# A change to a kernel

A Trainium2 kernel in raw Bass. Each change is traced through the code before it is run; then its result is given, and at the end why.

## The inputs

From the reference program:

~~~python
D_MODEL = 1024
BATCH = 1
SEQ = 256
DEPTH = 1
HEAD_DIM = 64
NSA_HEADS = 8
NSA_KV_HEADS = 2
NSA_GROUP = NSA_HEADS // NSA_KV_HEADS
SB_HEADS = 8
CMP_BLOCK = 32
CMP_STRIDE = 16
CMP_HIDDEN = HEAD_DIM
SEL_BLOCK = 64
SEL_TOPK = 16
WINDOW = 512
NSA_QBLOCK = 64
SB_QBLOCK = 128
N_BUCKETS = 32
MAX_DISTANCE = 128
D_FF = 4 * D_MODEL
EPS = 1e-6
FORCED_BONUS = 1e4
NEG_BLOCK = -1e9
NEG_LOGIT = -1e30
Q_A_W = NSA_HEADS * HEAD_DIM
KV_A_W = NSA_KV_HEADS * HEAD_DIM
GATE_A_W = NSA_HEADS * 3
SB_W = SB_HEADS * HEAD_DIM
IN_SPLITS = (Q_A_W, KV_A_W, KV_A_W, KV_A_W, KV_A_W, KV_A_W, KV_A_W, GATE_A_W, SB_W, SB_W, SB_W, D_MODEL, D_MODEL)
IN_WIDTH = Q_A_W + 6 * KV_A_W + GATE_A_W + 3 * SB_W + 2 * D_MODEL
MEM_LEN = 256
CHUNK = 128
SG_GROUPS = 8
SG_GROUP_DIM = 64
SG_WIDTH = SG_GROUPS * SG_GROUP_DIM
MLA_HEADS = 8
MLA_NOPE = 64
MLA_ROPE = 32
MLA_V = 64
MLA_QK = MLA_NOPE + MLA_ROPE
MLA_Q_RANK = 384
MLA_KV_RANK = 256
MLA_WIDTH = MLA_HEADS * MLA_V
MEM_HEADS = 4
COL_U = 0
def setup_inputs(seed=0):
    out = dict(first_inputs(seed))
    for name, value in second_inputs(seed + 1).items():
        if name != "x":
            out[name + "_2"] = value
    return out
def setup_inputs(seed=0):
    import zlib
    import numpy as np
    out = dict(_drawn_inputs(seed))
    spreads = {}
    factors = {'rel_bias': 3.27,
     'norm1_g': 8.0,
     'norm2_g': 5.325,
     'cmp_k_w1': 3.374,
     'cmp_k_w2': 3.211,
     'q_norm_g': 8.0,
     'k_norm_g': 8.0,
     'ffn1_norm_2': 2.901,
     'mix_norm_2': 2.846,
     'b_gate_2': 21.573,
     'sg_ln_g_2': 39.058,
     'sg_ln_b_2': 64.0,
     'mla_cq_norm_2': 8.0,
     'mla_ckv_norm_2': 8.0,
     'mla_q_norm_2': 8.0,
     'mla_k_norm_2': 8.0,
     'mem_norm_2': 8.0,
     'mem_q_norm_2': 8.0,
     'mem_k_norm_2': 8.0,
     'ffn2_norm_2': 10.623,
     'sg_b_2': 6.536}
    for name, (base, spread) in spreads.items():
        noise = np.random.default_rng([zlib.crc32(name.encode()), seed]).standard_normal(out[name].shape)
        drawn = base * np.exp(spread * noise) if base else spread * noise
        out[name] = __import__('jax').numpy.asarray(drawn.astype(out[name].dtype))
    for name, factor in factors.items():
        out[name] = (out[name] * factor).astype(out[name].dtype)
    return out
~~~

## The kernel

This version passes the check below. Parts that the changes do not touch are left out, as marked.

~~~python
from contextlib import ExitStack
import numpy as np
import concourse.bass as bass
from concourse import mybir
F32 = mybir.dt.float32
F32R = mybir.dt.float32r
I32 = mybir.dt.int32
ACT = mybir.ActivationFunctionType
ALU = mybir.AluOpType
AX = mybir.AxisListType
P = 128
T = 256
TT = T // P
D = 1024
KD = D // P
HD = 64
# ... lines 17 to 20 left out
N_CMP = 15
# ... lines 22 to 35 left out
ADA_EARLY = 16
ADA_SB = (0, 2, 2, 2, 1, 2, 0, 0)
ADA_IN_KEYS, ADA_BEFORE_SB, ADA_IN_NSA, ADA_IN_UP, ADA_IN_MIX = 2, 5, (1, 3), (0, 2, 4), (0, 1, 2, 5, 6)
ADA_NSA = ADA_BEFORE_SB + sum(ADA_SB) + ADA_RING
ADA_UP = ADA_NSA + len(ADA_IN_NSA)
ADA_MIX = ADA_UP + len(ADA_IN_UP)
FIRST_BANKS = {"vsb0": 0, "vsb1": 1, "vsw0": 2, "vsw1": 2, "kc": 3, "vc": 3, "kb0": 4, "kb1": 4, "kb2": 5, "kb3": 5,
# ... lines 43 to 48 stand in the diff
PI_2 = 0.0019350051879882812
PI_3 = float(np.float32(TWO_PI - PI_1 - PI_2))
PI_LIMIT = 3.1415925
C_QA, C_KC, C_VC, C_KS, C_VS, C_KW, C_VW, C_GA, C_QB, C_KB, C_VB, C_MA, C_MB = (
    0, 512, 640, 768, 896, 1024, 1152, 1280, 1304, 1816, 2328, 2840, 3864)
D_U, D_V, D_CQ, D_CKV, D_KR, D_QM, D_GATE = 0, 512, 1024, 1408, 1664, 1696, 2208
def span(first, n=P):
    return list(range(first, first + n))
def rot(cols):
    half = len(cols) // 2
    return cols[half:] + cols[:half]
# ... lines 60 to 63 left out
def stream_chunks():
    out = []
    def stationary(name, cols, rows):
        for r in rows:
            out.append((name, r, cols))
# ... lines 69 to 72 left out
    full = [span(k * P) for k in range(KD)]
# ... lines 74 to 80 left out
    stationary("w_in", span(C_GA), full)
    for c in (C_KS, C_KW):
        stationary("w_in", span(c), full)
    for b in range(4):
        stationary("w_in", span(b * HD, HD) + span((4 + b) * HD, HD), full)
# ... lines 86 to 88 left out
    for c in (C_MA, C_MB):
        for b in range(KD):
            stationary("w_in", span(c + b * P), full)
    for m in range(KD):
        if m == 0:
            stationary("w_up_sb", span(m * P), half)
            stationary("mem_w_kv_2", span(m // 2 * P), full)
        stationary("w_up_nsa", span(m * P), [span(b * HD, HD) + span((4 + b) * HD, HD) for b in range(4)])
        if m:
            stationary("w_up_sb", span(m * P), half)
        if m and m % 2 == 0:
            stationary("mem_w_kv_2", span(m // 2 * P), full)
    for m in range(KD):
        stationary("w_out", span(m * P), full)
    moving("mem_w_kv_2", 512, 512, KD)
    for m in range(KF):
        stationary("mlp_w1", span(m * P), full)
    for m in range(KD):
        stationary("mlp_w2", span(m * P), [span(k * P) for k in range(KF)])
    def swiglu(gu, down):
        for m in range(KF2):
            stationary(gu, span(m * P), full)
            stationary(gu, span(DFF2 + m * P), full)
# ... lines 112 to 114 left out
    for b in range(3):
        stationary("w_in_2", span(D_CQ + b * P), full)
    for b in range(2):
        stationary("w_in_2", span(D_CKV + b * P), full)
    stationary("w_in_2", 4 * span(D_KR, 32), full)
    for b in range(4):
        stationary("w_in_2", span(D_QM + b * P), full)
# ... lines 122 to 146 left out
VECTORS = [("norm1_g", 8), ("norm2_g", 8), ("ffn1_norm_2", 8), ("mix_norm_2", 8), ("ffn2_norm_2", 8),
# ... lines 148 to 151 left out
AT = {}
_n = 0
for _name, _k in VECTORS:
    AT[_name] = _n
    _n += _k
N_COLS = _n
# ... lines 158 to 276 left out
ROW_X, ROW_MEM, ROW_1, ROW_2, ROW_3, ROW_4 = range(6)
def build(nc, stream, ada, c_d, x_t, mem_t, cols_d, mats_d, buckets_d, table_d, pos_d, cmp_w2_d,
# ... lines 279 to 281 left out
    with ExitStack() as ctx:
        def sb(name, shape, dt=F32):
            return ctx.enter_context(nc.sbuf_tensor(name, shape, dt))
        def sem(name):
            return ctx.enter_context(nc.semaphore(name))
# ... lines 287 to 305 left out
        ada_acc = sb_split("ada_acc", [P, 2, D])
# ... lines 307 to 309 left out
        cols = sb("cols", [P, N_COLS])
        half_bias = sb("half_bias", [P, 24])
# ... lines 312 to 314 left out
        body = sb_split("body", [P, 64, T])
# ... lines 316 to 320 left out
        bias = shared[:, 16:24, :]
        attn_a, attn_b = shared[:, 24:28, :], shared[:, 28:32, :]
        attn_c = bias[:, 0:4, :]
        k_squares = bias[:, 4:8, :]
        mem_hi, mem_lo = shared[:, 4:12, :], bias
        attn_a_lo1, attn_b_lo1 = pair_k[:, 0:4, :], pair_q[:, 4:8, :]
        attn_a_lo2, attn_c_lo2 = pair_q[:, 0:4, :], bias[:, 4:8, :]
        cmp_sb = attn_a[0:CMP_ROWS, 0, :].rearrange("p (w c) -> p w c", w=2)
        cmp_w2 = attn_a[:, 1, :].rearrange("p (w c) -> p w c", w=2)
        gates, merged = wide[:, 0:24, :], wide[:, 24:32, :]
# ... lines 331 to 349 left out
        buckets, bias_line, sg_b = lines[0:33, 0:512], lines[0:8, 512:1024], lines[0:1, :]
# ... lines 351 to 357 left out
        ada_flat = flat(ada_acc[:, :, :])
# ... lines 359 to 369 left out
        row_squares = turned[:, :, :, :].rearrange("p a b c -> p (a b c)").rearrange("p (k t) -> p k t", t=T)
        pos_i = sb("pos_i", [P, T], I32)
        rope_n = row_squares[:, 0:4, :]
        rope = ada_ring[:, 0, :].rearrange("p (b t) -> p b t", t=T)
        sg_w = ada_ring[:, 1, :].rearrange("p (g t) -> p g t", t=P)
        sg_ln = ada_ring[:, 2, :].rearrange("p (w f) -> p w f", w=2)
# ... lines 376 to 382 stand in the diff
        slot_split_by_pool = sem("slot_split_by_pool")
        ada_full = [sem(f"ada_full{i}") for i in range(ADA_RING)]
        ada_early_full = [sem(f"ada_early_full{i}") for i in range(len(spare))]
        ada_summed = sem("ada_summed")
        bank_full = [sem(f"bank_full{b}") for b in range(8)]
        bank_free = [sem(f"bank_free{b}") for b in range(8)]
        loaded = {n: sem(f"loaded_{n}") for n in ("c", "x", "x_end", "mem", "mem_end", "mem_back", "cols", "mats", "bias_in", "small", "pos", "sg", "bias")}
# ... lines 390 to 396 stand in the diff
        row_squares_ready, row_rinv_ready = sem("row_squares_ready"), sem("row_rinv_ready")
        row_gathering, row_gathered = sem("row_gathering"), sem("row_gathered")
        rinv_ready, normed = sem("rinv_ready"), sem("normed")
        u_normed, u_rounded, u_ready = sem("u_normed"), sem("u_rounded"), sem("u_ready")
        mod_ready, half_bias_ready = sem("mod_ready"), sem("half_bias_ready")
        gate_t_ready, tanh_ready = sem("gate_t_ready"), sem("tanh_ready")
        cmp_tanh_ready, cmp_rinv_ready, cmp_k_ready = sem("cmp_tanh_ready"), sem("cmp_rinv_ready"), sem("cmp_k_ready")
        sb_log_ready, softplus_ready, sb_logits_ready = sem("sb_log_ready"), sem("softplus_ready"), sem("sb_logits_ready")
        logits_ready, weights_raw, weights_ready = sem("logits_ready"), sem("weights_raw"), sem("weights_ready")
        merged_raw, merged_rounded, merged_ready = sem("merged_raw"), sem("merged_rounded"), sem("merged_ready")
        silu_ready = sem("silu_ready")
        gate_scaled, half_copied = sem("gate_scaled"), sem("half_copied")
# ... lines 409 to 412 left out
        mask_rounded = sem("mask_rounded")
        lines_cleared = sem("lines_cleared")
        hidden_raw, hidden_rounded, hidden_ready = sem("hidden_raw"), sem("hidden_rounded"), sem("hidden_ready")
        latent_ready, k_pe_ready = sem("latent_ready"), sem("k_pe_ready")
        rope_angle_ready, rope_ready = sem("rope_angle_ready"), sem("rope_ready")
        sg_var_ready, sg_dev_ready, sg_ln_ready = sem("sg_var_ready"), sem("sg_dev_ready"), sem("sg_ln_ready")
        sg_ready = sem("sg_ready")
        branches_added = sem("branches_added")
        gelu_ready, raw_gate_ready = sem("gelu_ready"), sem("raw_gate_ready")
        ones_ready = sem("ones_ready")
        act_step, dve_step = sem("act_step"), sem("dve_step")
        def full(eng, name):
            b, k = where[name]
            eng.wait_ge(bank_full[b], k + 1)
# ... lines 427 to 431 left out
        nth_split = {n: q for q, n in enumerate(split_slots)}
        first_of_pool = nth_split[next(i for i, c in enumerate(stream_chunks()) if c[0] == "w_in" and c[2] == span(C_MB)) // SLOT]
# ... lines 434 to 437 left out
        def gathered_blocks(row):
            return KD - 3 if row in (ROW_1, ROW_3) else KD - 1
        slot_at = {"x_ss": 0, **{f"u{k}": 2 * k for k in range(KD)}}
# ... lines 441 to 446 left out
        def splitter(split):
            at = {"next": 0}
            def ahead(name, reach=HALVES):
                while at["next"] < len(split_slots) and split_slots[at["next"]] < slot_at[name] + reach:
                    split(at["next"], split_slots[at["next"]])
                    at["next"] += 1
            return ahead
        def bank(name):
            return psum[where[name][0]]
        def free(ins, name):
            ins.then_inc(bank_free[where[name][0]], 1)
        def mat(name):
            return mats[:, MAT[name], :]
        def col(name, i=0, rows=slice(0, P)):
            return cols[rows, AT[name] + i:AT[name] + i + 1]
        def chain(eng, s):
            n = [0]
            def step(ins):
                n[0] += 1
                ins.then_inc(s, 1)
                eng.wait_ge(s, n[0])
            return step
        def backwards(ap, last, n, by=1):
            (step, rows), *middle, (inner, _) = ap.ap
            return bass.AP(ap.tensor, ap.offset + last * inner, [[step, rows], *middle, [-by * inner, n]])
# ... lines 472 to 476 left out
        def _(sp):
# ... lines 478 to 487 left out
            for half, name in ((slice(0, 4), "x"), (slice(4, 8), "x_end")):
                sp.dma_start(x[:, half, :], x_t[:, half, :]).then_inc(loaded[name], 16)
            sp.dma_start(c_row, c_d).then_inc(loaded["c"], 16)
            sp.dma_start(cols[:, :], cols_d).then_inc(loaded["cols"], 16)
            sp.dma_start(buckets, buckets_d).then_inc(loaded["bias_in"], 16)
            sp.dma_start(table[:, :], table_d).then_inc(loaded["bias_in"], 16)
# ... lines 494 to 497 left out
            for k in range(RING // 2, KD):
                load_ada_early(k)
                if k + 1 == KD:
                    sp.dma_start(mats[:, 1:, :], mats_d[:, 1:, :]).then_inc(loaded["mats"], 16)
                for n in (2 * k, 2 * k + 1):
                    load_again(n)
                if k == KD // 2:
                    for half, name in ((slice(0, 4), "mem"), (slice(4, 8), "mem_end")):
                        sp.dma_start(mem_n[:, half, :], mem_t[:, half, :]).then_inc(loaded[name], 16)
            for n in range(FIRST_SLOTS, 3 * RING):
                load_again(n)
            sp.dma_start(cmp_w2, cmp_w2_d).then_inc(loaded["small"], 16)
            for e, rr in enumerate((LO, HI)):
                sp.dma_start(kc_ext.rearrange("p w h t -> p (w h) t")[rr, :, T - e:T - e + 32],
                             cmp_pos_d[rr, :].unsqueeze(1).to_broadcast([HD, 4, 32])).then_inc(loaded["small"], 16)
            sp.dma_start(pos_i[:, :], pos_d).then_inc(loaded["pos"], 16)
# ... lines 514 to 526 left out
        def _(pe):
            at = {"chunk": 0, "owed": 0, "squares": 0}
            def mm(out, lhs, rhs, start=False, stop=False):
                return nc.tensor.matmul(out, lhs, rhs, start=start, stop=stop, skip_group_check=True)
            def claim(name):
                b, k = where[name]
                if k:
                    pe.wait_ge(bank_free[b], k)
                return psum[b]
            def done(ins, name):
                ins.then_inc(bank_full[where[name][0]], 1)
                slot_at[name] = max(at["chunk"] - 1, 0) // SLOT
# ... lines 539 to 587 left out
            def project_first(name, rhs, rounded, ready, before, halfway=None):
                ps = claim(name)
                hi, lo = rhs
                chunk = at["chunk"]
# ... lines 592 to 604 left out
                done(ins, name)
            def project_first_two(names, rhs, rounded, ready, before, halfway=None):
                hi, lo = rhs
                ps, weights, chunks = [claim(n) for n in names], [], []
                for n in names:
                    chunks.append(at["chunk"])
                    slot_at[n] = chunks[-1] // SLOT
                    weights.append(take(KD))
                for part_of_k in (range(KD - 1), range(KD - 1, KD)):
                    for t, (w_hi, w_lo) in enumerate(weights):
# ... lines 615 to 621 left out
                for t, (w_hi, w_lo) in enumerate(weights):
# ... lines 623 to 630 left out
            def project_tokens(names, k, lhs, width, halfway=None, ready=None):
                ps = [claim(n) for n in names]
                hi, lo = lhs
                for i in range(k):
                    if halfway and i == k // 2:
                        halfway()
                    chunk = at["chunk"]
# ... lines 638 to 640 left out
                    for t in range(TT):
# ... lines 642 to 647 left out
                        if i == k - 1:
                            done(ins, names[t])
            def sum_squares(name, matrix, n=1):
                ps = claim("ss_" + name)
                for i in range(n):
                    q = at["squares"]
                    at["squares"] += 1
                    pe.wait_ge(squares_ready, q + 1)
                    ins = mm(ps[:, 0:T], mat(matrix), squares[:, q % SQ, :], i == 0, i == n - 1)
                done(ins, "ss_" + name)
            def sum_gathered(name, row):
                ps = claim(name)
                pe.wait_ge(row_gathered, row - ROW_1 + 1)
                n = gathered_blocks(row)
                mm(ps[:, 0:T], mat("ones"), row_squares[:, n - 1, :], True)
                for i in range(n, KD):
# ... lines 664 to 678 stand in the diff
                     bank(n)[:, 0:512 if n in ("vsb0", "vsb1") else T] for n in FIRST_BANKS}
            def opens(name):
                return name in ("vsb0", "vsb1", "vsw0", "kc", "kb0", "kb2", "qb0", "qb2")
            def first_tokens(names, k, w_hi, w_lo):
                for t, n in enumerate(names):
                    at_t = slice(t * P, (t + 1) * P)
# ... lines 685 to 687 left out
                    if k == KD - 1 and len(names) > 1 and n.startswith("vsb"):
                        done(ins, n)
# ... lines 690 to 694 left out
            def both_done(ins, k, a, b):
                if k == KD - 1:
                    ins.then_inc(bank_full[FIRST_BANKS[a]], 2)
                    slot_at[a] = slot_at[b] = (at["chunk"] - 1) // SLOT
            for n in FIRST_BANKS:
                if opens(n):
                    claim(n)
            for k in range(KD):
                chunk = at["chunk"]
                w_hi, w_lo = take(SLOT)
                pe.wait_ge(u_ready, ROW_X * KD + k + 1)
# ... lines 706 to 715 left out
                chunk = at["chunk"]
                w_hi, w_lo = take(SLOT)
                for i, (a, b) in enumerate((("kb0", "kb1"), ("kb2", "kb3"), ("qb0", "qb1"), ("qb2", "qb3"))):
# ... lines 719 to 727 left out
            ps = claim("mem_ss")
            pe.wait_ge(mem_summed, 3)
            done(mm(ps[:, 0:T], mat("ones"), mem_squares[:, 0, :], True, True), "mem_ss")
            project("kw", KD, u_parts)
            pe.wait_ge(loaded["mats"], 16)
# ... lines 733 to 736 left out
            pe.wait_ge(loaded["small"], 48)
            for w, n in enumerate("kv"):
# ... lines 739 to 742 left out
                ps = claim(name)
                for i in range(CMP_CHUNKS):
                    chunk = at["chunk"]
                    pair = take_plain()
                    for j in (2 * i, 2 * i + 1):
                        ins = mm(ps[0:CMP_ROWS, 0:HD], kc_windows[:, w, 2 * j:2 * j + 545:CMP_STRIDE],
                                 pair[:, j % 2 * HD:(j % 2 + 1) * HD], j == 0, j == 2 * CMP_CHUNKS - 1)
                    if i < CMP_CHUNKS - 1:
                        give_back(ins, chunk)
                done(ins, name)
            def cmp_turn():
                for w, n in enumerate("kv"):
# ... lines 755 to 881 left out
            pe.wait_ge(loaded["mem_back"], 32)
# ... lines 883 to 892 left out
            for m in range(KD):
                project(f"mix{m}", KD, (merged, merged_lo1), (lambda i: pe.wait_ge(merged_ready, i + 1)) if m == 0 else None)
# ... lines 895 to 1053 left out
        def _(pool):
# ... lines 1055 to 1058 left out
            at = {"q": first_of_pool, "gathered": 0}
# ... lines 1060 to 1067 left out
            pool.dma_start(bias_rows, bias_line).then_inc(bias_stored, 16)
# ... lines 1069 to 1071 left out
            pool.dma_start(bias, bass.AP(bias_rows.tensor, bias_rows.offset, [[1, P], [512, 8], [1, T]])
                           ).then_inc(loaded["bias"], 16)
# ... lines 1074 to 1079 left out
            pool.wait_ge(loaded["bias"], 16)
            for t, seen in enumerate((P // CMP_STRIDE - 1, N_CMP)):
                pool.tensor_copy(bias_cmp[:, :, t, 0:seen], backwards(bias, (seen - 1) * CMP_STRIDE, seen, CMP_STRIDE)).then_inc(lines_ready, 1)
# ... lines 1083 to 1090 left out
            def gather_squares(row, last, meanwhile=None):
                for i in range(1, gathered_blocks(row)):
                    split_slots_until(f"{last}{i}")
                    pool.wait_ge(row_squares_ready, row * KD + i + 1)
                    ins = pool.tensor_tensor(row_squares[:, i, :], row_squares[:, i - 1, :], row_squares[:, i, :], ALU.add)
                    if i < gathered_blocks(row) - 1:
                        at["gathered"] += 1
                        ins.then_inc(row_gathering, 1)
                        pool.wait_ge(row_gathering, at["gathered"])
                        if meanwhile:
                            meanwhile(i)
                ins.then_inc(row_gathered, 1)
                if meanwhile:
                    meanwhile(gathered_blocks(row) - 1)
# ... lines 1105 to 1107 left out
            pool.dma_start(R(mem_hi), mem_parts_kept[0]).then_inc(loaded["mem_back"], 16)
# ... lines 1109 to 1111 left out
            pool.dma_start(R(mem_lo), mem_parts_kept[1]).then_inc(loaded["mem_back"], 16)
            load_ada(ADA_UP, ADA_MIX)
            gather_squares(ROW_1, "mix", lambda i: load_ada(ADA_MIX + i - 1, ADA_MIX + i))
            split_slots_until("mem_v1")
            load_ada(ADA_MIX + gathered_blocks(ROW_1) - 1, 48 - ADA_EARLY)
            pool.wait_ge(ada_summed, 48)
            pool.dma_start(sg_w[:, :, :], sg_w_d).then_inc(loaded["sg"], 16)
            pool.dma_start(sg_ln[:, :, :], sg_ln_d).then_inc(loaded["sg"], 16)
            pool.memset(lines[:, :], 0.0).then_inc(lines_cleared, 1)
            pool.wait_ge(lines_cleared, 1)
            pool.dma_start(sg_b, sg_b_d).then_inc(loaded["sg"], 16)
            pool.wait_ge(loaded["sg"], 48)
            pool.affine_select(out=sg_w[:, :, :], in_=sg_w[:, :, :], compare_op=ALU.is_ge, fill=0.0, base=0,
                               pattern=[[0, 8], [1, P]], channel_multiplier=-1).then_inc(sg_w_ready, 1)
            for row, last in ((ROW_2, "w2_"), (ROW_3, "f1d"), (ROW_4, "mix2_")):
                gather_squares(row, last)
            split_slots_until("f2d7")
        @block.scalar
        def _(act):
            n_squares, n_rinv, n_row = [0], [0], [0]
            step = chain(act, act_step)
            a = nc.scalar.activation
            def round_slot(q, n):
# ... lines 1135 to 1137 left out
                a(R(slot_round(q)), slot_weights(n), ACT.Copy).then_inc(slot_rounded, 1)
            ahead = splitter(round_slot)
            def output(name, reach=HALVES):
                ahead(name, reach)
                full(act, name)
# ... lines 1143 to 1150 left out
            def inv_rms(name, width, last_reader):
# ... lines 1152 to 1154 left out
                free(a(log_ms[:, :], bank("ss_" + name)[:, 0:T], ACT.Ln, scale=1.0 / width, bias=col("eps")), "ss_" + name)
# ... lines 1156 to 1158 left out
                a(rinv[:, n % 2, :], log_ms[:, :], ACT.Exp, scale=-0.5).then_inc(rinv_ready, 1)
                act.wait_ge(rinv_ready, n + 1)
            def row_square(dst, src, ready=None):
                for i in range(KD):
                    if ready:
                        ready(i)
                    a(dst[:, i, :], src[:, i, :], ACT.Square).then_inc(row_squares_ready, 1)
            def row_inv(name, reach=HALVES):
                n_row[0] += 1
                output(name, reach)
                free(a(log_ms[:, :], bank(name)[:, 0:T], ACT.Ln, scale=1.0 / D, bias=col("eps")), name)
                evacuated(act, name)
                a(row_rinv[:, :], log_ms[:, :], ACT.Exp, scale=-0.5).then_inc(row_rinv_ready, 1)
                act.wait_ge(row_rinv_ready, n_row[0])
            def round_row(row, hi, lo):
                for i in range(KD):
                    act.wait_ge(u_normed, (row - (row > ROW_2)) * KD + i + 1)
# ... lines 1176 to 1183 stand in the diff
            def copy(dst, name, src=None, reach=HALVES, **kw):
                output(name, reach)
                free(a(dst, bank(name)[:, 0:T] if src is None else src, ACT.Copy, **kw), name)
            def spread_heads(dst, name):
                output(name)
                src = bank(name)[:, :].rearrange("p (b s d) -> p b s d", s=2, d=HD)
# ... lines 1190 to 1210 stand in the diff
                        a(mem_squares[:, i, :], mem_n[:, i, :], ACT.Square).then_inc(row_squares_ready, 1)
            act.wait_ge(zeros_ready, 3)
            for t in range(TT):
                output(f"vsw{t}")
            for t in range(TT):
                src = bank(f"vsw{t}")[:, t * T:(t + 1) * T].rearrange("p (r s d) -> p r s d", r=2, d=HD)
                a(vcat[:, t, :, 0, 0:HD], src[:, :, 0, :], ACT.Copy)
                free(a(vcat[:, t, :, 1, HD:P], src[:, :, 1, :], ACT.Copy), f"vsw{t}")
            for t in range(TT):
                spread_heads(pair_v[:, t, :, :], f"vsb{t}")
            for w, n in enumerate(("kc", "vc")):
                output(n)
                for h, own in enumerate((LO, HI)):
                    for e, rr in enumerate((LO, HI)):
                        ins = a(kc_ext[rr, w, h, 0:T - e], bank(n)[own, w * T + e:(w + 1) * T], ACT.Copy)
                free(ins, n)
            def key_blocks(first):
                for b in (first, first + 1):
                    output(f"kb{b}")
                    ps = bank(f"kb{b}")[:, b % 2 * T:(b % 2 + 1) * T]
                    a(pair_k[LO, 2 * b, :], ps[LO, :], ACT.Copy)
                    free(a(pair_k[HI, 2 * b + 1, :], ps[HI, :], ACT.Copy), f"kb{b}")
# ... lines 1233 to 1238 left out
            inv_rms("ks", HD, None)
            for b in range(4):
                square(f"qa{b}")
                inv_rms(f"qa{b - 1}" if b else "kw", HD, (lambda: taken((None, "ks", "kw", "qa0")[b])) if b else None)
                if b == 0:
                    round_row(ROW_MEM, mem_n, mem_n_lo)
            act.wait_ge(loaded["mats"], 16)
            a(ident_rounded[:, :], mat("ident"), ACT.Copy).then_inc(mask_rounded, 1)
            a(R(mat("not_before")), mat("not_before"), ACT.Copy).then_inc(mask_rounded, 1)
            for w, n in enumerate("kv"):
                copy(cmp_sb[:, w, :].rearrange("p (r c) -> p r c", r=2), f"cmp_hid_{n}",
                     bank(f"cmp_hid_{n}")[0:CMP_ROWS, 0:HD].unsqueeze(1).to_broadcast([CMP_ROWS, 2, HD]))
                if n == "k":
                    inv_rms("qa3", HD, lambda: taken("qa1"))
            def sb_log(h):
                output(f"sbz{h}")
                w = sbw[:, h % 2, :, :]
                step(a(w[:, 0, :], bank(f"sbz{h}")[:, 0:384], ACT.Abs))
                step(a(w[:, 0, :], w[:, 0, :], ACT.Exp, scale=-1.0))
                a(w[:, 1, :], w[:, 0, :], ACT.Ln, bias=1.0).then_inc(sb_log_ready, 1)
# ... lines 1259 to 1261 left out
            def exps(i, parts):
# ... lines 1263 to 1268 left out
                for k, (src, dst) in parts.items():
                    ins = a(dst, src, ACT.Exp, scale=-1.0 if i < 8 else 1.0, bias=stats[:, i % 2, 0, k:k + 1], accum_out=stats[:, i % 2, 1, k:k + 1])
                ins.then_inc(weights_raw, 1)
            def nsa_exp(i):
                w = nsa_weights[i % 2]
                at = [w[:, 0:128], w[:, 128:256], w[:, 256:512], w[:, 512:768], w[:, 768:768 + N_CMP], w[:, 784:784 + N_CMP]]
                exps(i, {k: (s, s) for k, s in enumerate(at)})
            act.wait_ge(mem_stored, 32)
            sb_log(0)
            for h in range(8):
                if h == 7:
                    nc.scalar.preload_act_table_set("exp_and_others")
                copy(gates[:, h, :], f"ma{h}", reach=HALVES if h else HALVES - 1)
                if h == 0:
                    nc.scalar.preload_act_table_set("exp_and_others")
                    for w, n in enumerate("kv"):
                        output(f"cmp_turn_{n}", HALVES - 1)
                        for s, rr in enumerate((LO, HI)):
                            ins = a(cmp_tanh[rr, w, 0:N_CMP], bank(f"cmp_turn_{n}")[rr, s * N_CMP:(s + 1) * N_CMP], ACT.Tanh, scale=0.5)
                        ins.then_inc(cmp_tanh_ready, 1)
                    output("ga_turn", HALVES - 1)
                    free(a(gate_tanh[:, :, :], bank("ga_turn")[:, 0:48].rearrange("p (t g) -> p t g", t=TT), ACT.Tanh, scale=0.5), "ga_turn")
                    nc.scalar.preload_act_table_set("natural_log_exp_and_others")
                if h == 1:
                    output("cmp_out_k")
                    a(cmp_k[:, 0, 0:N_CMP], bank("cmp_out_k")[:, 0:N_CMP], ACT.Copy)
# ... lines 1295 to 1298 left out
                    a(vcmp[0:N_CMP, 0, 0:HD], ps[0:N_CMP, 0:HD], ACT.Copy)
                    free(a(vcmp[0:N_CMP, 1, HD:P], ps[0:N_CMP, HD:P], ACT.Copy), "cmp_out_v")
                if h == 2:
                    output("ss_cmp")
                    free(a(cmp_k[:, 2, 0:N_CMP], bank("ss_cmp")[:, 0:N_CMP], ACT.Ln, scale=1.0 / HD, bias=col("eps")), "ss_cmp")
                    taken("ss_cmp")
                    a(cmp_k[:, 3, 0:N_CMP], cmp_k[:, 2, 0:N_CMP], ACT.Exp, scale=-0.5).then_inc(cmp_rinv_ready, 1)
# ... lines 1306 to 1310 left out
            for i in range(8):
                output(f"mb{i}")
                free(a(gates[:, 8 + i, :], bank(f"mb{i}")[:, 0:T], ACT.Tanh, scale=0.5), f"mb{i}")
                if i < 7:
                    nsa_exp(i + 1)
                for br, c in enumerate("sw"):
                    output(f"nsat{i}{c}")
                    ps = bank(f"nsat{i}{c}")
                    a(turned[:, i % 2, br, 0:384], ps[:, 0:384], ACT.Copy)
                    free(a(turned_c[0:N_CMP, i % 2, br, :], ps[0:N_CMP, 384:512], ACT.Copy), f"nsat{i}{c}")
                if i % 2 == 0:
                    taken(f"ma{i + 1}")
                    a(gates[:, i:i + 2, :], gates[:, i:i + 2, :], ACT.Tanh, scale=0.5).then_inc(tanh_ready, 1)
            def round_merged(before, lo, first=None, then=None):
                for m in range(KD):
# ... lines 1326 to 1330 left out
                    a(R(merged[:, m, :]), lo[:, m, :], ACT.Copy).then_inc(merged_rounded, 1)
# ... lines 1332 to 1335 left out
            def round_hidden(i):
                a(R(hidden[:, i, :]), hidden_lo[:, i, :], ACT.Copy).then_inc(hidden_rounded, 1)
            def memory_key_square(m):
                if m % 2 == 0:
                    square(f"mem_k{m // 2}")
            def memory_key_inv(m):
                b = m // 2
                if m % 2:
                    inv_rms(f"mem_k{b}", P, lambda: taken(f"mem_k{b - 2}" if b >= 2 else f"qa{b + 2}"))
            nc.scalar.preload_act_table_set("natural_log_exp_and_others")
# ... lines 1346 to 1352 stand in the diff
            def copy_half(dst, name):
                output(name)
                a(dst, bank(name)[:, T:2 * T], ACT.Copy).then_inc(half_copied, 1)
            for m in range(KF):
                output(f"w1_{m}")
                if m >= 2:
                    act.wait_ge(hidden_raw, m - 1)
# ... lines 1360 to 1368 left out
            def round_and_square(row, last, i, gain, after):
# ... lines 1370 to 1372 left out
                a(R(u[:, i, :]), x[:, i, :], ACT.Copy, scale=col(gain, i)).then_inc(u_rounded, 1)
                if after:
                    ahead(after)
                a(row_squares[:, i, :], x[:, i, :], ACT.Square).then_inc(row_squares_ready, 1)
            for i in range(KD):
                if i == 4:
                    nc.scalar.preload_act_table_set("natural_log_exp_and_others")
                round_and_square(ROW_2, "w2_", i, "ffn1_norm_2", None)
            row_inv("x2_ss")
            nc.scalar.preload_act_table_set("silu_and_others")
            def swiglu(p, before):
                for m in range(KF2):
# ... lines 1385 to 1394 left out
                    a(part[:, m % 2, :], part[:, m % 2, :], ACT.Silu).then_inc(silu_ready, 1)
# ... lines 1396 to 1403 left out
            def round_raw(i):
                taken(f"f1d{i}")
                a(R(raw[:, i, :]), x[:, i, :], ACT.Copy, scale=col("mix_norm_2", i)).then_inc(raw_rounded, 1)
# ... lines 1407 to 1411 left out
            nc.scalar.preload_act_table_set("natural_log_exp_and_others")
# ... lines 1413 to 1415 left out
            def latent_block(i, name, gain, k):
                square(name)
                free(a(latent[:, i, :], bank(name)[:, 0:T], ACT.Copy, scale=col(gain, k)), name)
# ... lines 1419 to 1471 left out
            a(sg_stat[:, :, 9], sg_stat[:, :, 8], ACT.Exp, scale=-0.5).then_inc(sg_dev_ready, 1)
# ... lines 1473 to 1487 left out
            act.wait_ge(half_bias_ready, 1)
            def two_gates(first):
                for g in (first, first + 1):
                    output(f"gate{g}")
                    free(a(gates[:, g, :], bank(f"gate{g}")[:, 0:T], ACT.Tanh, scale=0.5, bias=half_bias[:, g:g + 1]), f"gate{g}")
            attend(0)
            for i in range(12):
                if i < 10:
                    two_gates(2 * i + RAW_GATES)
                if i < RAW_GATES:
                    taken(f"gate{i}")
                    a(gates[:, i, :], gates[:, i, :], ACT.Tanh, scale=0.5, bias=half_bias[:, i:i + 1]).then_inc(raw_gate_ready, 1)
# ... lines 1500 to 1506 left out
            nc.scalar.preload_act_table_set("natural_log_exp_and_others")
# ... lines 1508 to 1510 left out
            nc.scalar.preload_act_table_set("silu_and_others")
# ... lines 1512 to 1515 left out
        def _(dve):
            v = nc.vector
            step = chain(dve, dve_step)
# ... lines 1519 to 1526 left out
            def output(name):
                ahead(name)
                full(dve, name)
# ... lines 1530 to 1532 left out
            def split_output(hi, lo, name):
                output(name)
                step(v.tensor_copy(R(hi), bank(name)[:, 0:T]))
# ... lines 1536 to 1541 left out
            def normalise(name, outs, gain, rows=(slice(0, P),)):
                ahead("ss_" + name)
                r = take_rinv()
                for out, rr in zip(outs, rows):
                    ins = v.scalar_tensor_tensor(out=out, in0=bank(name)[rr, 0:T], scalar=col(gain, 0, rr), in1=r[rr, :],
                                                 op0=ALU.mult, op1=ALU.mult)
                free(ins, name)
            def norm_row(hi, lo, src, gain, row, shift=None, meanwhile=None):
                dve.wait_ge(row_rinv_ready, row + 1)
                for i in range(KD):
                    v.scalar_tensor_tensor(out=lo[:, i, :], in0=src[:, i, :], scalar=gain[:, i:i + 1], in1=row_rinv[:, :],
                                           op0=ALU.mult, op1=ALU.mult).then_inc(u_normed, 1)
                if meanwhile:
                    meanwhile()
                for i in range(KD):
                    dve.wait_ge(u_rounded, row * KD + i + 1)
                    if shift is None:
                        ins = v.tensor_tensor(R(lo[:, i, :]), lo[:, i, :], R(hi[:, i, :]), ALU.subtract)
                    else:
                        ins = v.scalar_tensor_tensor(out=R(lo[:, i, :]), in0=lo[:, i, :], scalar=shift[:, i:i + 1],
                                                     in1=R(hi[:, i, :]), op0=ALU.add, op1=ALU.subtract)
                    ins.then_inc(u_ready, 1)
            def gains(name):
# ... lines 1565 to 1571 stand in the diff
                n_ada[0] += 1
                dve.wait_ge(ada_full[n % ADA_RING], 16 * (n // ADA_RING + 1))
                ada_sum(ada_ring[:, n % ADA_RING, :], 2 + n // KD, n % KD)
                if n == KD - 1:
                    dve.wait_ge(ada_summed, ADA_EARLY + KD)
                    v.tensor_scalar(mod[:, ada_part(2)], mod[:, ada_part(2)], 0.5, None, ALU.mult).then_inc(mod_ready, 1)
                if n == 3 * KD - 1:
                    dve.wait_ge(ada_summed, ADA_EARLY + 3 * KD)
# ... lines 1580 to 1590 stand in the diff
                    ada_sum(spare[e % len(spare)], j, k)
            def scaled(k):
                scale = mod[:, KD + k:KD + k + 1]
                dve.wait_ge(ada_summed, 2 * k + 1)
                step(v.scalar_tensor_tensor(out=scale, in0=scale, scalar=1.0, in1=col("norm1_g", k), op0=ALU.add, op1=ALU.mult))
                dve.wait_ge(row_rinv_ready, ROW_X + 1)
                v.scalar_tensor_tensor(out=u_lo[:, k, :], in0=x[:, k, :], scalar=scale, in1=row_rinv[:, :],
                                       op0=ALU.mult, op1=ALU.mult).then_inc(u_normed, 1)
            def low_part_of_u(i):
# ... lines 1600 to 1605 stand in the diff
                ahead(f"u{k}", 1)
                low_part_of_u(k)
                ahead(f"u{k}", 2)
                if k < KD - 1:
                    sum_early(k + 1)
                    scaled(k + 1)
            dve.wait_ge(row_squares_ready, (ROW_MEM + 1) * KD)
            for i, n in enumerate((4, 2, 1)):
                v.tensor_tensor(mem_squares[:, 0:n, :], mem_squares[:, 0:n, :], mem_squares[:, n:2 * n, :], ALU.add).then_inc(mem_summed, 1)
                dve.wait_ge(mem_summed, i + 1)
            for b in range(4):
                ahead("vsw0", 3 + b // 2)
                full(dve, f"qb{b}")
                free(v.tensor_scalar(pair_q[:, b, :], bank(f"qb{b}")[:, b % 2 * T:(b % 2 + 1) * T], HD ** -0.5, None, ALU.mult), f"qb{b}")
# ... lines 1620 to 1623 left out
            def key_norms(n, off):
# ... lines 1625 to 1627 left out
                for s, rr in enumerate((LO, HI)):
                    for first, dst in ((0, off), (P, late)):
                        ins = v.scalar_tensor_tensor(out=kcat[rr, s, dst:dst + P], in0=bank(n)[rr, first:first + P],
                                                     scalar=col("k_slc_norm" if n == "ks" else "k_win_norm", 0, rr),
                                                     in1=r[rr, first:first + P], op0=ALU.mult, op1=ALU.mult)
                free(ins, n)
            dve.wait_ge(zeros_ready, 3)
            def both_keys():
                key_norms("ks", 0)
                key_norms("kw", P)
            norm_row(mem_n, mem_n_lo, mem_n, gains("mem_norm_2"), ROW_MEM, None, both_keys)
            for b in range(4):
# ... lines 1640 to 1645 stand in the diff
                dve.wait_ge(sb_log_ready, h + 1)
                w = sbw[:, h % 2, :, :]
                step(v.scalar_tensor_tensor(out=w[:, 2, :], in0=bank(f"sbz{h}")[:, 0:384], scalar=0.0, in1=w[:, 1, :],
                                            op0=ALU.max, op1=ALU.add))
                v.tensor_tensor(w[:, 2, 0:P], w[:, 2, 0:P], before, ALU.mult)
                v.tensor_tensor(w[:, 2, T:T + P], w[:, 2, T:T + P], before, ALU.mult).then_inc(softplus_ready, 1)
            softplus(0)
            for h in range(8):
                if h == 0:
                    for w, n in enumerate("kv"):
# ... lines 1656 to 1658 left out
                        step(v.tensor_scalar(th, th, 0.5, 0.5, ALU.mult, ALU.add))
                        for s, rr in enumerate((LO, HI)):
# ... lines 1661 to 1664 left out
                    step(v.tensor_scalar(gate_tanh[:, :, :], gate_tanh[:, :, :], 0.5, 0.5, ALU.mult, ALU.add))
                    for t in range(TT):
                        g = gate_tanh[:, t, :].rearrange("p (h r) -> p h r", r=3)
                        v.tensor_copy(gate_t[:, :, 2 * t:2 * t + 2], g[:, :, 1:3])
                        v.tensor_scalar(gate_t[:, :, 4 + t], g[:, :, 0], col("sees_a_block", t), None, ALU.mult).then_inc(gate_t_ready, 1)
                if h == 2:
                    ahead("ss_cmp")
                    dve.wait_ge(cmp_rinv_ready, 1)
                    for s, rr in enumerate((LO, HI)):
                        ins = v.scalar_tensor_tensor(out=kcat[rr, s, T:T + N_CMP], in0=cmp_k[rr, 0, 0:N_CMP],
                                                     scalar=col("k_cmp_norm", 0, rr), in1=cmp_k[rr, 3, 0:N_CMP],
# ... lines 1676 to 1683 left out
            def nsa_logits(i):
                h = i // 2 + 4 * (i % 2)
                w, st = nsa_weights[i % 2], stats[:, i % 2, :, :]
                if i >= 2:
                    full(dve, f"nsat{i - 2}w")
                def add(at, ps, b, k):
                    n = b.shape[1]
                    return v.tensor_tensor_reduce(out=w[:, at:at + n], in0=ps, in1=b, scale=-HD ** -0.5, scalar=-NEG, op0=ALU.add, op1=ALU.min,
                                                  accum_out=st[:, 0, k:k + 1])
                own, all_keys = backwards(bias[:, h, :], P - 1, P), backwards(bias[:, h, :], T - 1, T)
                full(dve, f"nsa{i}b")
                ps = bank(f"nsa{i}b")
                add(T, ps[:, 0:T], all_keys, 2)
                free(add(2 * T, ps[:, T:2 * T], all_keys, 3), f"nsa{i}b")
                full(dve, f"nsa{i}a")
                ps = bank(f"nsa{i}a")
                add(0, ps[:, 0:P], own, 0)
                add(P, ps[:, P:T], own, 1)
                add(768, ps[:, T:T + N_CMP], bias_cmp[:, h, 0, :], 4)
                free(add(784, ps[:, 272:272 + N_CMP], bias_cmp[:, h, 1, :], 5), f"nsa{i}a")
            def scale_weights(i, n, parts, gate=None):
                dve.wait_ge(weights_raw, i + 1)
                st = stats[:, i % 2, :, :]
                step(v.tensor_scalar(st[:, 2, 0:n], st[:, 1, 0:n], 1e-30, None, ALU.max))
                step(v.reciprocal(st[:, 3 if gate is None else 2, 0:n], st[:, 2, 0:n]))
                if gate is not None:
                    step(v.tensor_tensor(st[:, 3, 0:n], st[:, 2, 0:n], gate, ALU.mult))
                for k, p in enumerate(parts):
# ... lines 1712 to 1717 left out
            dve.wait_ge(loaded["bias"], 16)
# ... lines 1719 to 1736 left out
            def rest_of_merged(n, m, lo):
                dve.wait_ge(merged_rounded, n + 1)
                v.tensor_tensor(R(lo[:, m, :]), lo[:, m, :], R(merged[:, m, :]), ALU.subtract).then_inc(merged_ready, 1)
# ... lines 1740 to 1742 left out
            for m in range(KD):
# ... lines 1744 to 1751 left out
                v.tensor_tensor(merged_lo1[:, m, :], merged_lo1[:, m, :], part[:, m % 2, :], ALU.add).then_inc(merged_raw, 1)
# ... lines 1753 to 1777 left out
            def rope_steps():
                dve.wait_ge(loaded["pos"], 16)
# ... lines 1780 to 1826 left out
            def add_and_split(last, gate, gain, row, reach_later=False):
                def low_part(i):
                    dve.wait_ge(u_rounded, row * KD + i + 1)
# ... lines 1830 to 1855 left out
            def swiglu(p, row, before):
                dve.wait_ge(row_rinv_ready, row + 1)
# ... lines 1858 to 1911 left out
            v.tensor_tensor(kr[:, 1, :], kr[:, 1, :], part[:, 0, :], ALU.add).then_inc(k_pe_ready, 1)
# ... lines 1913 to 1945 left out
            def sg_norm():
                ahead("su3")
                dve.wait_ge(sg_dev_ready, 1)
                dve.wait_ge(loaded["sg"], 48)
                for t in range(TT):
# ... lines 1951 to 1953 left out
                    v.tensor_tensor(s, s, sg_ln[:, 1, :], ALU.add).then_inc(sg_ln_ready, 1)
            def logits(i):
# ... lines 1956 to 1958 left out
                if i < 8:
# ... lines 1960 to 1962 left out
                    scale = 96 ** -0.5
# ... lines 1964 to 2008 left out
            def add_branch(m):
                taken(f"br_b{m}")
                v.tensor_tensor(merged_lo2[:, m, :], merged_lo2[:, m, :], part[:, m % 2, :], ALU.add).then_inc(branches_added, 1)
# ... lines 2012 to 2039 left out
            for m in range(KD):
                gate_branch(part[:, m % 2, :], 2 * KD + m, f"br_c{m}", False)
                evacuated(dve, f"br_c{m}")
                v.tensor_tensor(merged_lo2[:, m, :], merged_lo2[:, m, :], part[:, m % 2, :], ALU.add).then_inc(merged_raw, 1)
# ... lines 2044 to 2050 left out
def lay_out(a):
# ... lines 2052 to 2058 left out
    src = dict(sq)
    for n in ("cmp_k_w1", "cmp_v_w1"):
        pairs = sq[n].reshape(2 * CMP_CHUNKS, P, HD)
        src[n] = np.concatenate([pairs[0::2], pairs[1::2]], axis=2)
# ... lines 2063 to 2065 left out
    for i, (name, rows, cols) in enumerate(chunks):
# ... lines 2067 to 2084 left out
    cols = np.concatenate([np.asarray(vec[n], np.float32).reshape(c, P) for n, c in VECTORS]).T
# ... lines 2086 to 2110 left out
~~~

## The check

Each version is built for the chip and then run in the instruction-level simulator with its race detector on. The run must end, and the outputs must be finite and agree with the reference within bounds. A version can fail by a data race, a semaphore race, a deadlock, NaN or inf, wrong values, a read of memory that it has not written, or a refusal by the build. The simulator fills memory that was never written with NaN and refuses most reads of bytes that still belong to an earlier tile.

## Change 1, to the kernel above

~~~diff
--- before.py
+++ after.py
@@ -43,6 +43,8 @@
                "qb0": 6, "qb1": 6, "qb2": 7, "qb3": 7}
 BEFORE_FIRST = {"x_ss": 0, "bias": 1}
 FIRST_SLOTS = 16
+X_ALONE = 3
+X_ADDS = ((3, 4), (5, 6), (4, 6), (6, 7))
 BIG = 12582912.0
 TWO_PI = 6.283185307179586
 PI_1 = 6.28125
@@ -376,7 +378,7 @@
         spare = [ada_ring[:, i, :] for i in range(ADA_RING)]
         spare += [flat(bias[:, 0:4, :]), flat(bias[:, 4:8, :]), flat(attn_b), flat(qa[:, :, :]), flat(mem_v[:, :, :])]
         spare += [flat(pair_q[:, 4 * i:4 * i + 4, :]) for i in range(2)]
-        c_row, c_tanh = ada_acc[:, 0, :], ada_acc[:, 1, :]
+        c_row, c_silu = ada_acc[:, 0, :], ada_acc[:, 1, :]
         sg_stat = sb("sg_stat", [P, TT, 12])
         slot_full = [sem(f"slot_full{i}") for i in range(RING)]
         slot_used, slot_rounded, slot_split = sem("slot_used"), sem("slot_rounded"), sem("slot_split")
@@ -390,7 +392,7 @@
         mem_stored, mem_summed = sem("mem_stored"), sem("mem_summed")
         bias_stored, bias_cmp_filled = sem("bias_stored"), sem("bias_cmp_filled")
         stored = sem("stored")
-        c_tanh_ready = sem("c_tanh_ready")
+        c_silu_ready, x_squares_added = sem("c_silu_ready"), sem("x_squares_added")
         zeros_ready, lines_ready, sg_w_ready = sem("zeros_ready"), sem("lines_ready"), sem("sg_w_ready")
         squares_ready, k_squares_ready = sem("squares_ready"), sem("k_squares_ready")
         raw_rounded, raw_ready = sem("raw_rounded"), sem("raw_ready")
@@ -664,15 +666,14 @@
                     pe.wait_ge(row_squares_ready, row * KD + i + 1)
                     ins = mm(ps[:, 0:T], mat("ones"), row_squares[:, i, :], stop=i == KD - 1)
                 done(ins, name)
-            def sum_row(name, row, src):
-                ps = claim(name)
-                for i in range(KD):
-                    pe.wait_ge(row_squares_ready, row * KD + i + 1)
-                    ins = mm(ps[:, 0:T], mat("ones"), src[:, i, :], i == 0, i == KD - 1)
-                done(ins, name)
             u_parts, hidden_parts, mem_parts = (u, u_lo), (hidden, hidden_lo), (mem_hi, mem_lo)
             pe.wait_ge(ones_ready, 1)
-            sum_row("x_ss", ROW_X, merged)
+            ps = claim("x_ss")
+            for i in range(X_ALONE):
+                pe.wait_ge(row_squares_ready, ROW_X * KD + i + 1)
+                mm(ps[:, 0:T], mat("ones"), merged[:, i, :], i == 0)
+            pe.wait_ge(x_squares_added, len(X_ADDS))
+            done(mm(ps[:, 0:T], mat("ones"), merged[:, KD - 1, :], stop=True), "x_ss")
             pe.wait_ge(loaded["bias_in"], 32)
             done(mm(claim("bias")[0:8, 0:512], table[:, :], buckets[:, :], True, True), "bias")
             first = {n: bank(n)[:, T:2 * T] if n in ("vsw1", "vc", "kb1", "kb3", "qb1", "qb3") else
@@ -1176,8 +1177,8 @@
                     a(R(hi[:, i, :]), lo[:, i, :], ACT.Copy).then_inc(u_rounded, 1)
             def shift_row(row, shift, meanwhile=None):
                 for i in range(KD):
-                    if meanwhile and i in (2, 6):
-                        ahead(meanwhile, i // 6)
+                    if meanwhile and i == 6:
+                        ahead(meanwhile, 3)
                     act.wait_ge(u_normed, (row - (row > ROW_2)) * KD + i + 1)
                     a(R(u[:, i, :]), u_lo[:, i, :], ACT.Identity,
                       bias=mod[:, shift * 8 + i:shift * 8 + i + 1]).then_inc(u_rounded, 1)
@@ -1190,21 +1191,23 @@
                 dst = dst.rearrange("p (b s) c -> p b s c", s=2)
                 a(dst[:, :, 0, 0:HD], src[:, :, 0, :], ACT.Copy)
                 free(a(dst[:, :, 1, HD:P], src[:, :, 1, :], ACT.Copy), name)
-            nc.scalar.preload_act_table_set("exp_and_others")
+            nc.scalar.preload_act_table_set("silu_and_others")
             act.wait_ge(loaded["x"], 16)
             row_square(merged, x, lambda i: act.wait_ge(loaded["x_end"], 16) if i == KD // 2 else None)
             act.wait_ge(loaded["c"], 16)
-            a(c_tanh, c_row, ACT.Tanh, scale=0.5).then_inc(c_tanh_ready, 1)
+            a(c_silu, c_row, ACT.Silu).then_inc(c_silu_ready, 1)
             nc.scalar.preload_act_table_set("natural_log_exp_and_others")
             act.wait_ge(loaded["cols"], 16)
             row_inv("x_ss", 0)
-            full(act, "bias")
-            free(a(bias_line, bank("bias")[0:8, :], ACT.Copy, scale=HD ** 0.5), "bias")
             for k in range(KD):
-                ahead(f"u{k}", 2)
+                ahead(f"u{k}", 1)
                 act.wait_ge(u_normed, ROW_X * KD + k + 1)
                 act.wait_ge(ada_summed, 2 * k + 2)
                 a(R(u[:, k, :]), u_lo[:, k, :], ACT.Identity, bias=mod[:, k:k + 1]).then_inc(u_rounded, 1)
+                if k == 0:
+                    full(act, "bias")
+                    free(a(bias_line, bank("bias")[0:8, :], ACT.Copy, scale=HD ** 0.5), "bias")
+                ahead(f"u{k}", 2)
                 if k >= KD // 2:
                     for i in (2 * k - KD, 2 * k + 1 - KD):
                         act.wait_ge(loaded["mem" if i < KD // 2 else "mem_end"], 16)
@@ -1346,7 +1349,8 @@
             round_merged(0, merged_lo1, memory_key_inv, memory_key_square)
             row_square(row_squares, x, lambda i: taken(f"mix{i}"))
             row_inv("x1_ss")
-            shift_row(ROW_1, 3)
+            ahead("mem_v0", 2)
+            shift_row(ROW_1, 3, "mem_v0")
             for t in range(TT):
                 copy(mem_v[:, t, :], f"mem_v{t}", bank(f"mem_v{t}")[:, :])
             nc.scalar.preload_act_table_set("silu_and_others")
@@ -1565,7 +1569,7 @@
                 return cols[:, AT[name]:AT[name] + KD]
             def ada_sum(w, j, c):
                 at = j * KD + c
-                v.tensor_tensor_reduce(out=w, in0=w, in1=c_row, scale=0.5, scalar=col("ada_b", at), op0=ALU.mult, op1=ALU.add,
+                v.tensor_tensor_reduce(out=w, in0=w, in1=c_silu, scale=1.0, scalar=col("ada_b", at), op0=ALU.mult, op1=ALU.add,
                                        accum_out=mod[:, at:at + 1]).then_inc(ada_summed, 1)
             def ada_step():
                 n = n_ada[0]
@@ -1580,11 +1584,12 @@
                     v.scalar_tensor_tensor(out=mod[:, ada_part(4)], in0=mod[:, ada_part(4)], scalar=1.0, in1=gains("norm2_g"),
                                            op0=ALU.add, op1=ALU.mult).then_inc(mod_ready, 1)
             v.memset(mat("ones"), 1.0).then_inc(ones_ready, 1)
-            dve.wait_ge(loaded["cols"], 16)
-            v.tensor_scalar(half_bias[:, :], cols[:, AT["b_gate_2"]:AT["b_gate_2"] + 24], 0.5, None, ALU.mult).then_inc(half_bias_ready, 1)
-            dve.wait_ge(loaded["c"], 16)
-            dve.wait_ge(c_tanh_ready, 1)
-            step(v.scalar_tensor_tensor(out=c_row, in0=c_tanh, scalar=1.0, in1=c_row, op0=ALU.add, op1=ALU.mult))
+            for n, (i, j) in enumerate(X_ADDS):
+                dve.wait_ge(row_squares_ready, ROW_X * KD + max(i, j) + 1)
+                v.tensor_tensor(merged[:, j, :], merged[:, i, :], merged[:, j, :], ALU.add).then_inc(x_squares_added, 1)
+                if (i, j) in X_ADDS[2:]:
+                    dve.wait_ge(x_squares_added, n + 1)
+            dve.wait_ge(c_silu_ready, 1)
             def sum_early(k):
                 for e, j in ((2 * k, 1), (2 * k + 1, 0)):
                     dve.wait_ge(ada_early_full[e % len(spare)], 16 * (e // len(spare) + 1))
@@ -1600,6 +1605,7 @@
                 dve.wait_ge(u_rounded, ROW_X * KD + i + 1)
                 v.scalar_tensor_tensor(out=R(u_lo[:, i, :]), in0=u_lo[:, i, :], scalar=mod[:, i:i + 1], in1=R(u[:, i, :]),
                                        op0=ALU.add, op1=ALU.subtract).then_inc(u_ready, 1)
+            dve.wait_ge(loaded["cols"], 16)
             sum_early(0)
             scaled(0)
             for k in range(KD):
@@ -1640,6 +1646,7 @@
                 if b < ADA_BEFORE_SB - ADA_IN_KEYS:
                     ada_step()
                 normalise(f"qa{b}", [qa[:, b, :]], "q_norm")
+            v.tensor_scalar(half_bias[:, :], cols[:, AT["b_gate_2"]:AT["b_gate_2"] + 24], 0.5, None, ALU.mult).then_inc(half_bias_ready, 1)
             before = mat("before")
             def softplus(h):
                 ahead(f"sbz{h}")
~~~

### Trace

1. Inventory, in diff order.
   - Constants: adds `X_ALONE = 3` and `X_ADDS` with four pairs.
   - `c_tanh` (`ada_acc[:, 1, :]`) becomes `c_silu`. Semaphore `c_tanh_ready` becomes `c_silu_ready`, and `x_squares_added` is new.
   - PE: `sum_row` is removed. x_ss is now three matmuls on `merged[:, 0:3]` plus one on `merged[:, 7, :]`.
   - `shift_row`: `ahead(meanwhile, 3)` only at i == 6.
   - ACT start: the silu table set, `ACT.Silu` into `c_silu`, the bias copy moved behind u0, and `ahead` split into reach 1 and reach 2.
   - ACT after x1_ss: `ahead("mem_v0", 2)` and a `meanwhile` argument.
   - DVE: `ada_sum` reads `c_silu` with scale 1.0. The in-place c step is gone, four adds on `merged` are new, the cols wait moves down, and `half_bias` moves after the qa loop.

2. Arithmetic of the sum. The pairs (i, j) run `merged[j] = merged[i] + merged[j]`.
   - n=0: block 4 = s3+s4.
   - n=1: block 6 = s5+s6.
   - n=2: block 6 = s3+s4+s5+s6.
   - n=3: block 7 = s3+...+s7.
   PE adds s0, s1, s2 and block 7, so all eight squares are counted once. The flags are start at i=0, then none, then stop on the last matmul, which is one proper group in bank 0.

3. Are the squares from ACT ready for each add? The wait is `row_squares_ready >= max(i, j) + 1`: 5, 7, 7, 8. ACT's `row_square` increments once per block in order, and its queue is strict FIFO. Blocks 3 and 4 are complete at 5, blocks 5 and 6 at 7, and block 7 at 8. The ACT to DVE edges hold.

4. Do the adds order against each other? The emitted DVE stream is:
   - wait row_squares_ready 5; add0 writes block 4, increment to 1.
   - wait 7; add1 writes block 6, increment to 2.
   - wait row_squares_ready 7 again; add2 reads blocks 4 and 6, writes block 6, increment to 3; then `dve.wait_ge(x_squares_added, 3)`.
   - wait row_squares_ready 8; add3 reads blocks 6 and 7, increment to 4; then wait 4.
   The guard is `if (i, j) in X_ADDS[2:]`, and `X_ADDS[2:]` is ((4, 6), (6, 7)). The wait stands after the instruction. Hence nothing waits for `x_squares_added >= 2` between add1 and add2.

5. Does anything else close that gap? The second wait for `row_squares_ready` 7 is on ACT's semaphore and says nothing about DVE's own writes. add1 writes `merged[:, 6, :]`, and the very next engine instruction reads all of it as `in1`. The Trainium skill's VectorE page states that the pipeline DRAIN is not a visibility fence and that a same-engine read after write needs the semaphore, though one intervening DVE op also removes the measured staleness. For block 4, add1 does lie between writer and reader. For block 6 nothing does. The write and the read of block 6 are unordered on every schedule.

6. Is this kind of pair treated as needing a wait elsewhere in the code? The `mem_squares` fold next to it runs `dve.wait_ge(mem_summed, i + 1)` after every add, `chain` waits after each dependent step, and add2 to add3 here has its own wait of 3. So add1 to add2 is the one dependent pair in this chain left bare.

7. PE side of the new sum. `pe.wait_ge(x_squares_added, len(X_ADDS))` is 4, which only add3 can complete, as DVE makes all four increments in its queue order. The last matmul reads block 7 after that. Blocks 0 to 2 are never written by DVE. This edge is sound.

8. `c_silu`. ACT waits for `loaded["c"]` 16, writes `c_silu` and increments; DVE waits `c_silu_ready` 1 before any `ada_sum`. The old value was (tanh(c/2)+1)·c with scale 0.5, which is c·sigmoid(c), that is silu(c); scale 1.0 matches. Nothing printed still reads `c_tanh`. The removed `loaded["c"]` wait on DVE is covered through ACT, since DVE no longer touches `c_row`.

9. Moved cols wait. `col("ada_b", at)` is first read in `sum_early(0)`, and `dve.wait_ge(loaded["cols"], 16)` now stands directly above it. `half_bias` reads `cols` later still, and its reader waits `half_bias_ready` 1. Both accesses stay covered.

10. Can the later bias copy deadlock? PE's `claim("vsb1")` needs bank 1 freed by the copy. The copy now needs u_normed 1 and ada_summed 2. Those come from DVE's `sum_early(0)` and `scaled(0)`, which depend on `row_rinv_ready`, DMA loads and `c_silu`, not on vsb1. The reach-1 `ahead` touches slot 0 only, part of the initial fill. No cycle shows.

11. `ahead("mem_v0", 2)` and reach 3 may change how early slots are rounded. `HALVES`, `RING` and the slot rounding body are partly left out, so the depth cannot be counted. The memory value projection reads memory parts rather than the shifted row, and no printed line makes it wait on `shift_row`.

12. Table sets. Square runs under the silu set before Silu, and the Trainium skill counts cheap functions as filler in every set, though it does not name Square. The build also inserts loads where needed, so the preload cannot give a wrong function.

13. Weighing. The only fault found is the missing wait between add1 and add2 on `merged[:, 6, :]`: a VectorE write followed at once by a VectorE read of the same bytes, ordered by no semaphore. It is present on every schedule and comes very early in the run. Stale data would disturb the row's mean square, but the race detector should meet the unordered pair first. The forecast is a data race.

Verdict before the run: it fails with a data race (chance of passing: 5 in 100).

### Result

The version failed with a data race.

~~~text
RaceCondition: Single-core race (core 0)
READ(body) without proper synchronization with prior op WRITE(body) which is DVE instruction #2, but this READ is only synchronized with DVE instructions through #0.
Prior Instruction I-10636 : DVE TensorTensor wait:S[row_squares_ready]>=5 out=[dt.float32@body_set+15360:[[16384, 128], [1, 256]]] in=[dt.float32@body_set+15104:[[16384, 128], [1, 256]], dt.float32@body_set+15360:[[16384, 128], [1, 256]]] op=AluOpType.add  update:S[x_squares_added]++1
Current Instruction I-10640 : DVE TensorTensor wait:S[row_squares_ready]>=7 out=[dt.float32@body_set+15872:[[16384, 128], [1, 256]]] in=[dt.float32@body_set+15360:[[16384, 128], [1, 256]], dt.float32@body_set+15872:[[16384, 128], [1, 256]]] op=AluOpType.add  update:S[x_squares_added]++1
~~~

## Trying a fix

Step 4 names the missing wait for `x_squares_added` 2. The message shows it on block 4: 15360 / 256 is body block 60, `merged[:, 4, :]`, written by add0 (I-10636) and read by add2 (I-10640). A wait of 2 before add2 also covers add1's block 6.

~~~diff
--- before.py
+++ after.py
@@ -1588,5 +1588,5 @@
                 dve.wait_ge(row_squares_ready, ROW_X * KD + max(i, j) + 1)
                 v.tensor_tensor(merged[:, j, :], merged[:, i, :], merged[:, j, :], ALU.add).then_inc(x_squares_added, 1)
-                if (i, j) in X_ADDS[2:]:
+                if (i, j) in X_ADDS[1:]:
                     dve.wait_ge(x_squares_added, n + 1)
             dve.wait_ge(c_silu_ready, 1)
~~~

The guard now also holds for pair (5, 6), so DVE waits for `x_squares_added` 2 before add2. Only add0 and add1 can have incremented by then, so both writes have landed and the wait cannot deadlock. The waits of 3 and 4 stay. The remaining risk is a second fault that the early stop hid, most likely in the deeper `ahead` calls around `mem_v0`, whose slot limits rest on left-out lines. Chance of passing: 85 in 100.

The patched version passed the check.

The run confirms that the wait of 2 after the (5, 6) add, ahead of the (4, 6) add, clears the reported race. No second fault showed, so the forecast's worry about the `ahead` calls, which rested on left-out lines, did not come true in the simulator. It is a cure and gives up no part of the change. The patched version was not run on a chip.

## Why change 1 failed

The deciding rule is in the Trainium skill's VectorE page and in the message: queue order and DRAIN do not make a same-engine read-after-write safe. Before the change no DVE add touched `merged` here: `sum_row` had PE read each square after ACT's count and accumulate in PSUM.

On a chip it is unclear (not run): the page says one intervening DVE op removes the measured staleness, which fits block 4. Block 6 has none, but its whole-block, same-order read differs from the measured tail and scalar reads.

The trace in hindsight. Steps 4 and 5 decided it: the wait stands after the add, so nothing waits for `x_squares_added` at 2 before the add of (4, 6).

Step 6 is false in "add1 to add2 is the one dependent pair in this chain left bare": add0 to add2, through block 4, is bare too, so two pairs are, and block 4's is the one reported. Step 13 repeats this in "The only fault found is the missing wait between add1 and add2".

Step 10 leaned on an unprinted initial slot fill, and step 11 left slot depths open. The failing run settles neither, but the patched version keeps those lines and passes, so they raise no fault in the simulator.

To carry over. When a VectorE or ScalarE instruction reads what earlier instructions of the same engine wrote, write down which of them made its inputs, and check that a wait which covers their completion stands before the reader. A wait that stands only after it orders nothing for that read.
